# A change to a kernel

A Trainium2 kernel in Tile for eight cores. Each change is traced through the code before it is run; then its result is given, and at the end why.

## The inputs

From the reference program:

~~~python
D_MODEL = 1024
BATCH = 1
SEQ = 512
DEPTH = 1
D_MIX = D_MODEL
D_ATTN = D_MIX // 2
D_LRU = D_MIX - D_ATTN
HEAD_DIM = 64
N_ATTN_HEADS = D_ATTN // HEAD_DIM
N_LRU_BLOCKS = 8
LRU_BLOCK = D_LRU // N_LRU_BLOCKS
CONV_WIDTH = 4
RG_C = 8.0
MOBA_BLOCK = 256
MOBA_TOPK = 3
Q_CHUNK = 32
D_IN = 4 * D_ATTN + 2 * D_LRU
EPS = 1e-6
kernel_name = "hybrid_moba_rglru_adaln"
_drawn_inputs = setup_float32
def setup_float32(seed: int = 0) -> dict:
    key = jax.random.key(0)
    ks = jax.random.split(key, 20)
    f32 = jnp.float32
    L = DEPTH
    nrm = lambda k, shape, s: jax.random.normal(k, shape, f32) * s
    u = jax.random.uniform(ks[13], (L, D_LRU), f32, 0.9, 0.999)
    a0 = u ** (1.0 / RG_C)
    return {
        "x": jax.random.normal(ks[0], (BATCH, SEQ, D_MODEL), f32),
        "c": jax.random.normal(ks[1], (BATCH, D_MODEL), f32),
        "norm_w": 1.0 + nrm(ks[2], (L, D_MODEL), 0.05),
        "ada_w": nrm(ks[3], (L, D_MODEL, 3 * D_MODEL), D_MODEL ** -0.5),
        "ada_b": nrm(ks[4], (L, 3 * D_MODEL), 0.01),
        "w_in": nrm(ks[5], (L, D_MODEL, D_IN), D_MODEL ** -0.5),
        "conv_w": nrm(ks[6], (L, CONV_WIDTH, D_LRU), CONV_WIDTH ** -0.5),
        "conv_b": nrm(ks[7], (L, D_LRU), 0.01),
        "rg_a_w": nrm(ks[8], (L, N_LRU_BLOCKS, LRU_BLOCK, LRU_BLOCK), LRU_BLOCK ** -0.5),
        "rg_a_b": nrm(ks[9], (L, D_LRU), 0.01),
        "rg_x_w": nrm(ks[10], (L, N_LRU_BLOCKS, LRU_BLOCK, LRU_BLOCK), LRU_BLOCK ** -0.5),
        "rg_x_b": nrm(ks[11], (L, D_LRU), 0.01),
        "rg_lambda": jnp.log(a0) - jnp.log1p(-a0),
        "attn_out_norm_w": 1.0 + nrm(ks[14], (L, D_ATTN), 0.05),
        "lru_out_norm_w": 1.0 + nrm(ks[15], (L, D_LRU), 0.05),
        "w_out": nrm(ks[16], (L, D_MIX, D_MODEL), D_MIX ** -0.5),
        "final_norm_w": 1.0 + nrm(ks[17], (D_MODEL,), 0.05),
    }
def setup_float32(seed=0):
    import zlib
    import numpy as np
    out = dict(_drawn_inputs(seed))
    spreads = {}
    factors = {'ada_b': 4.631,
     'conv_b': 8.0,
     'rg_a_b': 59.939,
     'rg_x_b': 23.333,
     'attn_out_norm_w': 3.379,
     'lru_out_norm_w': 3.894}
    for name, (base, spread) in spreads.items():
        noise = np.random.default_rng([zlib.crc32(name.encode()), seed]).standard_normal(out[name].shape)
        drawn = base * np.exp(spread * noise) if base else spread * noise
        out[name] = __import__('jax').numpy.asarray(drawn.astype(out[name].dtype))
    for name, factor in factors.items():
        out[name] = (out[name] * factor).astype(out[name].dtype)
    return out
def setup_inputs():
    return {k: jnp.asarray(v).astype(jnp.bfloat16) for k, v in setup_float32(0).items()}
~~~

## The kernel

This version passes the check below.

~~~python
import numpy as np
import ml_dtypes
from contextlib import ExitStack
from concourse import mybir
import concourse.bass as bass
from concourse.libnrt import PhysicalAddress, get_dma_mask_from_physical, logical_to_physical_core_id
AL = mybir.AluOpType
AF = mybir.ActivationFunctionType
BF = mybir.dt.bfloat16
F32 = mybir.dt.float32
AX = mybir.AxisListType
R8 = ("core_a", "core_b", "hbm")
G = [list(range(8))]
NEG = -1.0e30
EPS = 1e-6
LNEXP = "natural_log_exp_and_others"
def input_shard_spec():
    return {
        "x": (None, R8, None),
        "c": (None, R8),
        "ada_w": (None, R8, None),
        "conv_w": (None, None, R8),
        "conv_b": (None, R8),
        "rg_a_w": (None, R8, None, None),
        "rg_x_w": (None, R8, None, None),
        "rg_a_b": (None, R8),
        "rg_x_b": (None, R8),
        "rg_lambda": (None, R8),
        "attn_out_norm_w": (None, R8),
        "lru_out_norm_w": (None, R8),
    }
def _alibi_rows():
    pos = np.arange(512)
    hi, lo = (pos // 256) * 256.0, pos % 256.0
    one = np.ones(512)
    aug = []
    for h in range(8):
        s = 2.0 ** -(h + 1)
        q = np.stack([one, one, -s * hi, -s * lo])
        k = np.stack([s * hi, s * lo, one, one])
        aug.append(np.stack([q, k], axis=1))
    return np.stack(aug).astype(ml_dtypes.bfloat16)
def _consts():
    p, c = np.arange(128)[:, None], np.arange(128)[None, :]
    mats = [p == c, p // 2 == c // 2, p % 64 == c % 64, p // 64 == c // 64]
    return np.concatenate([m.astype(np.float32) for m in mats], axis=1).astype(ml_dtypes.bfloat16)
def _masks():
    p, c = np.arange(128)[:, None], np.arange(128)[None, :]
    return np.concatenate([np.where(c <= p, 0.0, NEG), np.where(p <= c, 0.0, NEG)], axis=1).astype(ml_dtypes.bfloat16)
def kernel(tc, ins, outs):
    nc = tc.nc
    V, S, P, T, Y = nc.vector, nc.scalar, nc.gpsimd, nc.tensor, nc.sync
    out = outs[0]
    aug_d = nc.inline_tensor(_alibi_rows(), name="augtab")
    cst_d = nc.inline_tensor(_consts(), name="csttab")
    msk_d = nc.inline_tensor(_masks(), name="msktab")
    with ExitStack() as es:
        sb = es.enter_context(tc.sbuf_pool(name="sb", bufs=1))
        ps = es.enter_context(tc.psum_pool(name="ps", bufs=1))
        pid = Y.partition_id()
        es.enter_context(tc.manual_schedule())
        def st(shape, dt, name):
            return sb.tile(shape, dt, name=name)
        def pt_(shape, dt, name, tag):
            return ps.tile(shape, dt, name=name, tag=tag)
        xs = st([128, 512], BF, "xs")
        aw = [st([128, 2048], BF, "aw0"), st([128, 1024], BF, "aw2")]
        ccol = st([128, 1], BF, "ccol")
        XL, Q, K, ZA, ZL, VV = range(6)
        seg = {XL: 4, Q: 0, K: 1, ZA: 3, ZL: 5, VV: 2}
        wxl = st([128, 8, 64], BF, "wxl")
        wqq = st([128, 8, 64], BF, "wqq")
        wkk = st([128, 8, 64], BF, "wkk")
        wzz = st([128, 8, 128], BF, "wzz")
        wvv = st([128, 8, 64], BF, "wvv")
        wt = {XL: wxl[:], Q: wqq[:], K: wkk[:], ZA: wzz[:, :, 0:64], ZL: wzz[:, :, 64:128], VV: wvv[:]}
        qkT = st([68, 2, 512], BF, "qkT")
        qT, kT = qkT[:, 0], qkT[:, 1]
        sv0 = st([32, 128], BF, "sv0")
        sv1 = st([6, 128], BF, "sv1")
        sv2 = st([1, 128], BF, "sv2")
        rg = st([128, 192], BF, "rg")
        wo = [st([128, 2, 1024], BF, f"wo{i}") for i in range(4)]
        fnb = st([128, 512], BF, "fnb")
        xr = st([128, 512], BF, "xr")
        cst = st([128, 512], BF, "cst")
        ident, pair, pair64, bones = (cst[:, 128 * i:128 * i + 128] for i in range(4))
        msk = st([128, 256], BF, "msk")
        mq, mk = msk[:, 0:128], msk[:, 128:256]
        onesb = st([128, 128], BF, "onesb")
        wz = st([128, 512], BF, "wz")
        e1 = st([128, 8, 16], F32, "e1")
        e2 = st([128, 8, 8], F32, "e2")
        xg = [st([128, 8, 128], BF, f"xg{i}") for i in range(4)]
        yr = st([128, 8, 2, 64], BF, "yr")
        P.dma_start(out=cst[:], in_=cst_d[:, :])
        ces = ExitStack()
        cc = ces.enter_context(tc.collective(replica_groups=G, sems=7,
                                             shared_outs=[e1[:], e2[:], yr[:]] + [t[:] for t in xg]))
        wv = ins["w_in"][0].rearrange("(k p) (s h d) -> s h p k d", p=128, s=6, h=8)
        def load_wi(s):
            Y.dma_start(out=wt[s], in_=wv[seg[s]][bass.ds(pid, 1)][0])
        def dup(n):
            return ins[n][0:1, :].unsqueeze(1).to_broadcast([1, 2, 64])
        Y.dma_start(out=xs[:], in_=ins["x"][0].rearrange("t (h f) -> (t h) f", h=2))
        Y.dma_start(out=aw[0][:], in_=ins["ada_w"][0][:, 0:2048])
        for s in (XL, Q, K):
            load_wi(s)
        S.dma_start(out=ccol[:], in_=ins["c"][0].rearrange("(p o) -> p o", o=1))
        P.dma_start(out=sv0[24:32, :], in_=ins["norm_w"][0].rearrange("(g p) -> g p", p=128))
        S.preload_act_table_set(LNEXP)
        P.dma_start(out=sv0[0:24, :], in_=ins["ada_b"][0].rearrange("(g p) -> g p", p=128))
        P.dma_start(out=sv1[0:2, :], in_=ins["conv_w"][0].rearrange("(a b) d -> a (b d)", a=2))
        P.dma_start(out=rg[0:64, 0:64], in_=ins["rg_a_w"][0, 0])
        P.dma_start(out=rg[0:64, 64:128], in_=ins["rg_x_w"][0, 0])
        P.dma_start(out=sv1[5:6, :].rearrange("o (r d) -> o r d", r=2), in_=dup("rg_lambda"))
        for i, n in enumerate(["conv_b", "rg_a_b", "rg_x_b"]):
            Y.dma_start(out=sv1[2 + i:3 + i, :].rearrange("o (r d) -> o r d", r=2), in_=dup(n))
        V.memset(wz[:], 0.0)
        V.memset(onesb[:], 1.0)
        eps = st([128, 1], F32, "eps")
        V.memset(eps[:], EPS)
        x2 = st([128, 516], BF, "x2")
        V.memset(x2[:, 0:4], 0.0)
        vn = st([128, 4, 65], BF, "vn")
        V.memset(vn[:, :, 64:65], 1.0)
        wps = pt_([128, 512], F32, "wps", "b0")
        def warm(n, cols=512):
            for _ in range(n):
                T.matmul(wps[:, 0:cols], lhsT=wz[:, 0:128], rhs=wz[:, 0:cols], start=True, stop=True)
        warm(5)
        warm(1, 256)
        sq = st([128, 256], BF, "sq")
        sq2 = st([128, 256], BF, "sq2")
        xsb = st([128, 1], BF, "xsb")
        xsb2 = st([128, 1], BF, "xsb2")
        with nc.allow_low_precision(reason="sums of squares in bf16 feed a second accumulation in fp32"):
            V.scalar_tensor_tensor(sq[:], xs[:, 0:256], 1.0, xs[:, 0:256], op0=AL.mult, op1=AL.mult, accum_out=xsb[:, 0:1])
            S.activation(sq2[:], xs[:, 256:512], AF.Square, accum_out=xsb2[:])
        sps = pt_([128, 1], F32, "sps", "b1")
        T.matmul(sps[:], lhsT=pair, rhs=xsb[:], start=True, stop=False)
        T.matmul(sps[:], lhsT=pair, rhs=xsb2[:], start=False, stop=True)
        warm(5, 256)
        t1 = st([128, 1], F32, "t1")
        S.activation(t1[:], ccol[:], AF.Exp, scale=-1.0)
        rx = st([128, 1], F32, "rx")
        S.activation(rx[:], sps[:], AF.Ln, scale=1.0 / 1024, bias=eps[:])
        S.activation(rx[:], rx[:], AF.Exp, scale=-0.5)
        xh = st([128, 512], BF, "xh")
        V.tensor_scalar_mul(xh[:], xs[:], rx[:])
        V.tensor_scalar_add(t1[:], t1[:], 1.0)
        V.reciprocal(t1[:], t1[:])
        sc = st([128, 1], BF, "sc")
        V.tensor_mul(sc[:], t1[:], ccol[:])
        xht = [st([128, 2, 64], BF, f"xht{i}") for i in range(4)]
        xtp = [pt_([128, 2, 64, 2], BF, f"xtp{i}", t) for i, t in ((0, "b2"), (1, "b7"))]
        for q in range(4):
            T.transpose(xtp[q // 2][:, q % 2].rearrange("p t h -> p (t h)"), xh[:, 128 * q:128 * q + 128], ident)
        V.tensor_copy(xht[0][:], xtp[0][:, :, :, 0])
        S.copy(xht[1][:], xtp[1][:, :, :, 0])
        V.tensor_copy(xht[2][:], xtp[0][:, :, :, 1])
        S.copy(xht[3][:], xtp[1][:, :, :, 1])
        mps = pt_([128, 64], F32, "mps", "b3")
        for g in range(16):
            T.matmul(mps[:, g:g + 1], lhsT=aw[0][:, 128 * g:128 * g + 128], rhs=sc[:], start=True, stop=True)
        m1 = st([128, 16], F32, "m1")
        V.tensor_copy(m1[:], mps[:, 0:16])
        i1 = cc.remote_dma_broadcast_einops(e1[:], m1[:], remote_sem=cc.sems[0], repeat="R p f -> S p R f")
        i2 = [cc.remote_dma_broadcast_einops(xg[i][:], xht[i][:].rearrange("p q t -> p (q t)"),
                                             remote_sem=cc.sems[1 + i], repeat="R p f -> S p R f") for i in range(4)]
        cc.wait_inc(cc.sems[0], i1, acquire=[e1[:]])
        for i in range(4):
            cc.wait_inc(cc.sems[1 + i], i2[i], acquire=[xg[i][:]])
        svp = pt_([128, 40], BF, "svp", "b6")
        T.transpose(svp[:, 0:32], sv0[:], ident[0:32, 0:32])
        cv = st([128, 64], F32, "cv")
        V.tensor_copy(cv[:, 0:32], svp[:, 0:32])
        warm(8)
        S.copy(rg[64:128, 0:128], rg[0:64, 0:128])
        for h in range(2):
            P.tensor_copy(rg[64 * h:64 * h + 64, 128:192], ident[64 * h:64 * h + 64, 64 * h:64 * h + 64])
        lB = st([128, 192], BF, "lB")
        lA = st([128, 192], BF, "lA")
        md = st([128, 24], F32, "md")
        V.tensor_reduce(md[:, 0:16], e1[:].rearrange("p r g -> p g r"), axis=AX.X, op=AL.add)
        V.memset(wvv[0:1, 0:1, 0:1], 0.0)
        load_wi(VV)
        Y.dma_start(out=msk[:], in_=msk_d[:, :])
        Y.dma_start(out=qkT[64:68], in_=aug_d[bass.ds(pid, 1)][0])
        for i, n in enumerate(["attn_out_norm_w", "lru_out_norm_w"]):
            Y.dma_start(out=sv2[0:1, 64 * i:64 * i + 64], in_=ins[n][0:1, :])
        load_wi(ZA)
        load_wi(ZL)
        Y.dma_start(out=aw[1][:], in_=ins["ada_w"][0][:, 2048:3072])
        for q in range(4):
            for h in range(2):
                Y.dma_start(out=wo[q][64 * h:64 * h + 64],
                            in_=ins["w_out"][0][512 * h + 128 * q:512 * h + 128 * q + 128, :].rearrange("(r d) c -> d r c", d=64))
        for h in range(2):
            Y.dma_start(out=xr[64 * h:64 * h + 64, :], in_=ins["x"][0][:, 512 * h:512 * h + 512])
            Y.dma_start(out=fnb[64 * h:64 * h + 64, :],
                        in_=ins["final_norm_w"][512 * h:512 * h + 512].unsqueeze(0).to_broadcast([64, 512]))
        V.tensor_add(md[:, 0:16], md[:, 0:16], cv[:, 0:16])
        sca = st([128, 8], F32, "sca")
        V.scalar_tensor_tensor(sca[:], md[:, 8:16], 1.0, cv[:, 24:32], op0=AL.add, op1=AL.mult)
        hT = [st([128, 512], BF, f"hT{k}") for k in range(8)]
        def make_h(k, on_act):
            o = hT[k][:].rearrange("p (r t) -> p r t", r=8)
            i_ = xg[k // 2][:].rearrange("p r (k t) -> p r k t", k=2)[:, :, k % 2]
            if on_act:
                S.activation(o, i_, AF.Identity, scale=sca[:, k:k + 1], bias=md[:, k:k + 1])
            else:
                V.tensor_scalar(o, i_, sca[:, k:k + 1], md[:, k:k + 1], op0=AL.mult, op1=AL.add)
        for k in range(6):
            make_h(k, False)
        T.transpose(svp[:, 32:38], sv1[:], ident[0:6, 0:6])
        V.tensor_copy(cv[:, 40:46], svp[:, 32:38])
        cvb = st([128, 1], BF, "cvb")
        V.tensor_copy(cvb[:], cv[:, 42:43])
        for k in range(6, 8):
            make_h(k, False)
        ab = st([128, 1], F32, "ab")
        S.activation(ab[:], cv[:, 45:46], AF.Abs)
        S.activation(ab[:], ab[:], AF.Exp, scale=-1.0)
        S.activation(ab[:], ab[:], AF.Ln, bias=1.0)
        P.tensor_scalar(lB[:], rg[:], cv[:, 40:41], 1.0, op0=AL.mult, op1=AL.mult)
        P.tensor_scalar(lA[:], rg[:], cv[:, 41:42], 1.0, op0=AL.mult, op1=AL.mult)
        pxl = [pt_([128, 256], F32, f"pxl{i}", f"b{i}") for i in range(2)]
        pqq = pt_([128, 256], F32, "pqq", "b2")
        pkk = pt_([128, 256], F32, "pkk", "b4")
        gbp = pt_([128, 2], F32, "gbp", "b5")
        def proj(s, k):
            for i in range(2):
                dst = pxl[i] if s == XL else {Q: pqq, K: pkk}[s]
                T.matmul(dst[64 * i:64 * i + 64, :], lhsT=wt[s][:, k], rhs=hT[k][:, 256 * i:256 * i + 256],
                         start=(k == 0), stop=(k == 7))
        NQ = 4
        for k in range(8):
            proj(XL, k)
            if 1 <= k <= NQ:
                proj(Q, k - 1)
                proj(K, k - 1)
        for g in range(2):
            for h in range(2):
                T.matmul(gbp[64 * h:64 * h + 64, g:g + 1], lhsT=rg[0:64, 64 * g:64 * g + 64], rhs=cvb[0:64, :],
                         start=True, stop=True)
        for k in range(NQ, 7):
            proj(Q, k)
            proj(K, k)
        proj(K, 7)
        proj(Q, 7)
        mn = st([128, 1], F32, "mn")
        V.tensor_scalar(mn[:], cv[:, 45:46], -1.0, 0.0, op0=AL.mult, op1=AL.max)
        V.tensor_add(mn[:], mn[:], ab[:])
        n8 = st([128, 1], F32, "n8")
        V.tensor_copy(x2[0:64, 4:260], pxl[0][0:64, :])
        S.copy(x2[0:64, 260:516], pxl[1][64:128, :])
        V.tensor_copy(x2[64:128, 259:515], pxl[1][64:128, :])
        S.copy(x2[64:128, 3:259], pxl[0][0:64, :])
        V.tensor_scalar_mul(n8[:], mn[:], -8.0)
        ngb = st([128, 2], F32, "ngb")
        V.scalar_tensor_tensor(ngb[:], gbp[:], -1.0, cv[:, 43:45], op0=AL.mult, op1=AL.subtract)
        ogr = ([0, 1, 2], [4, 5, 6], [3, 7])
        og = [st([128, len(g), 512], BF, f"og{i}") for i, g in enumerate(ogr)]
        for t in og:
            P.memset(t[:], 0.0)
        vp = pt_([128, 4, 64], F32, "vp", "b0")
        def proj_v(j):
            for k in range(8):
                T.matmul(vp[:, j], lhsT=hT[k][:, 128 * j:128 * j + 128], rhs=wvv[:, k, :], start=(k == 0), stop=(k == 7))
        gp = [pt_([128, 256], F32, f"gp{g}", t) for g, t in enumerate(("b5", "b6", "b7"))]
        for g in range(3):
            for h in range(2):
                dst = gp[g][64 * h:64 * h + 64, :]
                T.matmul(dst, lhsT=lA[:, 64 * g:64 * g + 64], rhs=x2[:, 256 * h + 3:256 * h + 259], start=True, stop=False)
                T.matmul(dst, lhsT=lB[:, 64 * g:64 * g + 64], rhs=x2[:, 256 * h + 1:256 * h + 257], start=False, stop=True)
        V.tensor_copy(kT[0:64, 0:256], pkk[0:64, :])
        S.activation(qT[0:64, 256:512], pqq[64:128, :], AF.Copy, scale=0.125)
        V.tensor_copy(kT[0:64, 256:512], pkk[64:128, :])
        S.activation(qT[0:64, 0:256], pqq[0:64, :], AF.Copy, scale=0.125)
        svr = pt_([128, 1], F32, "svr", "b3")
        T.matmul(svr[:], lhsT=sv2[:], rhs=ident[0:1, 0:1], start=True, stop=True)
        V.tensor_copy(cv[:, 46:47], svr[:])
        eg = st([128, 2, 256], F32, "eg")
        S.activation(eg[:, 0], gp[0][:], AF.Exp, scale=-1.0, bias=ngb[:, 0:1])
        S.activation(eg[:, 1], gp[1][:], AF.Exp, scale=-1.0, bias=ngb[:, 1:2])
        S.activation(eg[:], eg[:], AF.Ln, bias=1.0)
        S.activation(eg[:, 0], eg[:, 0], AF.Exp, scale=-1.0)
        la = st([128, 256], F32, "la")
        S.activation(la[:], eg[:, 0], AF.Exp, scale=n8[:])
        S.activation(eg[:, 1], eg[:, 1], AF.Exp, scale=-1.0)
        nm = st([128, 4], F32, "nm")
        dg = st([128, 4, 128], BF, "dg")
        pt = st([128, 4, 4, 128], BF, "pt")
        stags = {3: "b1", 2: "b2", 1: "b4", 0: "b5"}
        ttags = {3: "b6", 2: "b1", 1: "b2", 0: "b4"}
        def scores(i):
            n = 128 * (i + 1)
            sp = pt_([128, 512], F32, f"sp{i}", stags[i])[:, 0:n]
            T.matmul(sp, lhsT=qT[:, 128 * i:128 * i + 128], rhs=kT[:, 0:n], start=True, stop=False)
            T.matmul(sp[:, n - 128:n], lhsT=ident, rhs=mq, start=False, stop=True)
            V.tensor_reduce(nm[:, i:i + 1], sp, axis=AX.X, op=AL.max, negate=True)
        def diag(i):
            V.tensor_scalar_mul(dg[:, i], ident, nm[:, i:i + 1])
        def scoresT(i):
            tp = pt_([128, 4, 128], F32, f"tp{i}", ttags[i])[:, 0:i + 1]
            T.matmul(tp, lhsT=onesb[:], rhs=dg[:, i].unsqueeze(1).to_broadcast([128, i + 1, 128]), start=True, stop=False)
            T.matmul(tp[:, i], lhsT=ident, rhs=mk, start=False, stop=False)
            for j in range(i + 1):
                T.matmul(tp[:, j], lhsT=kT[:, 128 * j:128 * j + 128], rhs=qT[:, 128 * i:128 * i + 128], start=False, stop=(j == i))
            S.activation(pt[:, i, 0:i + 1], tp, AF.Exp)
        ix = st([128, 256], F32, "ix")
        na2 = st([128, 256], F32, "na2")
        l1 = st([128, 256], F32, "l1")
        bb = st([128, 256], F32, "bb")
        hh = st([128, 256], F32, "hh")
        h0 = st([128, 1], F32, "h0")
        pz = pt_([128, 512], F32, "pz", "b3")
        zc = st([128, 512], BF, "zc")
        zl = st([64, 256], BF, "zl")
        zh = st([128, 512], BF, "zh")
        ez = st([128, 512], F32, "ez")
        sg = st([128, 512], BF, "sg")
        pay = st([128, 8, 2, 64], BF, "pay")
        def four(ap):
            return ap.rearrange("p (s t) -> p s t", s=4)
        P.tensor_mul(na2[:], la[:], la[:])
        proj_v(0)
        scores(3)
        diag(3)
        scores(2)
        scores(1)
        diag(2)
        scores(0)
        diag(1)
        diag(0)
        def proj_z(lo, hi):
            for k in range(lo, hi):
                for b in range(2):
                    T.matmul(pz[64 * b:64 * b + 64, :], lhsT=wt[(ZA, ZL)[b]][:, k], rhs=hT[k][:], start=(k == 0), stop=(k == 7))
        proj_z(0, 2)
        scoresT(3)
        S.activation(l1[:], na2[:], AF.Ln, scale=float(2.0 ** -23 - 1.0), bias=1.0)
        S.activation(l1[:], l1[:], AF.Exp, scale=0.5)
        V.scalar_tensor_tensor(ix[:], gp[2][:], cv[:, 42:43], eg[:, 1], op0=AL.add, op1=AL.mult)
        proj_z(2, 4)
        scoresT(2)
        proj_z(4, 8)
        S.activation(ez[:], pz[:], AF.Exp, scale=-1.0)
        S.activation(ez[:], ez[:], AF.Ln, bias=1.0)
        scoresT(1)
        scoresT(0)
        proj_v(1)
        proj_v(2)
        proj_v(3)
        V.tensor_mul(bb[:], l1[:], ix[:])
        V.tensor_tensor_scan(hh[0:64, :], la[0:64, :], bb[0:64, :], 0.0, op0=AL.mult, op1=AL.add)
        V.tensor_copy(h0[64:128, :], hh[0:64, 255:256])
        V.tensor_tensor_scan(hh[64:128, :], la[64:128, :], bb[64:128, :], h0[64:128, :], op0=AL.mult, op1=AL.add)
        V.tensor_scalar_mul(zc[:], pz[:], cv[:, 46:47])
        V.tensor_copy(zl[:], zc[64:128, 0:256])
        S.copy(vn[:, :, 0:64], vp[:])
        for h in range(2):
            hs = slice(64 * h, 64 * h + 64)
            P.tensor_mul(pay[64:128, 4 * h:4 * h + 4, 1], four(hh[hs, :]), four(hh[hs, :]))
        for h in range(2):
            hs = slice(64 * h, 64 * h + 64)
            P.tensor_mul(zh[64:128, 256 * h:256 * h + 256], zl[:] if h == 0 else zc[64:128, 256:512], hh[hs, :])
        S.activation(sg[:], ez[:], AF.Exp, scale=-1.0)
        wps1 = pt_([128, 512], F32, "wps1", "b3")
        def warm1(n, cols=512):
            for _ in range(n):
                T.matmul(wps1[:, 0:cols], lhsT=wz[:, 0:128], rhs=wz[:, 0:cols], start=True, stop=True)
        rc = st([128, 4, 1], F32, "rc")
        yq = st([128, 4, 64], BF, "yq")
        gza = st([64, 512], BF, "gza")
        pv = [pt_([128, 2, 65], F32, f"pv{h}", t) for h, t in ((0, "b7"), (1, "b5"))]
        yt = [pt_([64, 256], BF, f"yt{h}", ("b6", "b1")[h]) for h in range(2)]
        def attn_out(h):
            for i in (2 * h + 1, 2 * h):
                for j in range(i + 1):
                    T.matmul(pv[h][:, i % 2], lhsT=pt[:, i, j], rhs=vn[:, j], start=(j == 0), stop=(j == i))
            V.reciprocal(rc[:, 2 * h:2 * h + 2], pv[h][:, :, 64:65])
            V.tensor_mul(yq[:, 2 * h:2 * h + 2], pv[h][:, :, 0:64], rc[:, 2 * h:2 * h + 2].to_broadcast([128, 2, 64]))
        def attn_t(h):
            for i in (2 * h + 1, 2 * h):
                T.transpose(yt[h][:, 128 * (i % 2):128 * (i % 2) + 128], yq[:, i], ident)
        mps2 = pt_([128, 8], F32, "mps2", "b4")
        for g in range(8):
            T.matmul(mps2[:, g:g + 1], lhsT=aw[1][:, 128 * g:128 * g + 128], rhs=sc[:], start=True, stop=True)
        m2 = st([128, 8], F32, "m2")
        S.copy(m2[:], mps2[:])
        i3 = cc.remote_dma_broadcast_einops(e2[:], m2[:], remote_sem=cc.sems[5], repeat="R p f -> S p R f")
        attn_out(1)
        attn_out(0)
        warm1(3)
        attn_t(1)
        attn_t(0)
        warm1(2)
        V.tensor_mul(gza[:], zc[0:64, :], sg[0:64, :])
        V.tensor_mul(pay[64:128, :, 0], zh[64:128, :].rearrange("p (s t) -> p s t", s=8),
                     sg[64:128, :].rearrange("p (s t) -> p s t", s=8))
        for h in (1, 0):
            V.tensor_mul(pay[0:64, 4 * h:4 * h + 4, 0], four(yt[h][:]), four(gza[:, 256 * h:256 * h + 256]))
            S.activation(pay[0:64, 4 * h:4 * h + 4, 1], four(yt[h][:]), AF.Square)
        i1 = cc.remote_dma_broadcast_einops(yr[:].rearrange("p s a t -> p s (a t)"), pay[:].rearrange("p s a t -> p s (a t)"),
                                            remote_sem=cc.sems[6], rearrange="R p S f -> S p R f")
        cc.wait_inc(cc.sems[5], i3, acquire=[e2[:]])
        gm = st([128, 8], F32, "gm")
        gmb = st([128, 8], BF, "gmb")
        V.tensor_reduce(gm[:], e2[:].rearrange("p r g -> p g r"), axis=AX.X, op=AL.add)
        V.tensor_add(gmb[:], gm[:], cv[:, 16:24])
        gtp = pt_([8, 128], BF, "gtp", "b2")
        T.transpose(gtp[:], gmb[:], ident)
        gts = st([8, 128], BF, "gts")
        V.tensor_copy(gts[:], gtp[:])
        gbb = pt_([128, 4, 128], F32, "gbb", "b7")
        for m in range(8):
            hf = m // 4
            T.matmul(gbb[64 * hf:64 * hf + 64, m % 4], lhsT=ident[0:8, m:m + 1].to_broadcast([8, 64]), rhs=gts[:], start=True, stop=True)
        gb = st([128, 512], BF, "gb")
        S.copy(gb[:], gbb[:].rearrange("p m c -> p (m c)"))
        cc.wait_inc(cc.sems[6], i1, acquire=[yr[:]])
        ces.close()
        warm1(4)
        ssp = pt_([128, 64], F32, "ssp", "b0")
        for r in range(8):
            T.matmul(ssp[:], lhsT=bones, rhs=yr[:, r, 1], start=(r == 0), stop=(r == 7))
        rs = st([128, 64], F32, "rs")
        S.activation(rs[:], ssp[:], AF.Ln, scale=1.0 / 512, bias=eps[:])
        rsb = st([128, 64], BF, "rsb")
        S.activation(rsb[:], rs[:], AF.Exp, scale=-0.5)
        yn = st([128, 8, 64], BF, "yn")
        V.tensor_mul(yn[:], yr[:, :, 0], rsb[:].unsqueeze(1).to_broadcast([128, 8, 64]))
        zp = [pt_([128, n], F32, f"zp{i}", t) for i, (n, t) in enumerate(((256, "b2"), (128, "b6"), (128, "b5")))]
        zcol = [slice(0, 256), slice(256, 384), slice(384, 512)]
        def out_proj(c):
            for r in range(8):
                for hf in range(2):
                    T.matmul(zp[c][64 * hf:64 * hf + 64, :], lhsT=yn[:, r],
                             rhs=wo[r // 2][:, r % 2, 512 * hf + zcol[c].start:512 * hf + zcol[c].stop], start=(r == 0), stop=(r == 7))
        for c in range(3):
            out_proj(c)
        z1 = st([128, 512], BF, "z1")
        z = st([128, 512], BF, "z")
        zq = st([128, 512], BF, "zq")
        zss = st([128, 3], BF, "zss")
        zf = st([128, 512], BF, "zf")
        for c in range(3):
            cs = zcol[c]
            V.tensor_mul(z1[:, cs], zp[c][:], gb[:, cs])
            V.tensor_add(z[:, cs], z1[:, cs], xr[:, cs])
            with nc.allow_low_precision(reason="sums of squares in bf16 feed a second accumulation in fp32"):
                S.activation(zq[:, cs], z[:, cs], AF.Square, accum_out=zss[:, c:c + 1])
        V.tensor_mul(zf[:], z[:], fnb[:])
        zsp = pt_([128, 1], F32, "zsp", "b1")
        for c in range(3):
            T.matmul(zsp[:], lhsT=pair64, rhs=zss[:, c:c + 1], start=(c == 0), stop=(c == 2))
        rz = st([128, 1], F32, "rz")
        S.activation(rz[:], zsp[:], AF.Ln, scale=1.0 / 1024, bias=eps[:])
        S.activation(rz[:], rz[:], AF.Exp, scale=-0.5)
        of = st([128, 512], BF, "of")
        V.tensor_scalar_mul(of[:], zf[:], rz[:])
        with tc.collective(replica_groups=G, shared_outs=[t[:] for t in og], sems=3) as cc:
            for arm in tc.SwitchCoreId([mybir.EngineType.Pool]):
                rank = arm.logical % 8
                phys = [logical_to_physical_core_id(arm.logical - rank + r, arm.node_id_4) for r in range(8)]
                root = PhysicalAddress.from_phys(phys[0], node_id=arm.node_id_4)
                masks = [get_dma_mask_from_physical(p, phys[0]) for p in phys]
                (n,) = [i for i, g in enumerate(ogr) if rank in g]
                cc.remote_dma(og[n][:, ogr[n].index(rank)], of[:], remote_sem=cc.sems[n], pid=root.pnc,
                              routing_id=root.rid, dma_engine_mask=masks[rank])
                if rank == 0:
                    for i, g in enumerate(ogr):
                        cc.wait_inc(cc.sems[i], sum(bin(masks[r]).count("1") for r in g), acquire=[og[i][:]])
        ov = out[0].rearrange("(r t) (h f) -> h t r f", r=8, h=2)
        for i, g in enumerate(ogr):
            for h in range(2):
                Y.dma_start(out=ov[h][:, g[0]:g[-1] + 1:g[1] - g[0]], in_=og[i][64 * h:64 * h + 64])
~~~

## The check

Each version is built for the chip and then run in the instruction-level simulator with its race detector on. The run must end, and the outputs must be finite and agree with the reference within bounds. A version can fail by a data race, a semaphore race, a deadlock, NaN or inf, wrong values, a read of memory that it has not written, or a refusal by the build. The simulator fills memory that was never written with NaN and refuses most reads of bytes that still belong to an earlier tile. Tile gives a tile its slot at its first write; tiles of one tag take their slots in the order in which the code first writes them, while other ready work may be reordered; a deadlock over slots is found when the kernel is built. The race detector takes semaphore waits and drains, with what follows from them, as order. Queue order serves between TensorE's matmuls and transposes, except in the row-tile case below; on another engine it does not order a compute instruction's write after an earlier compute instruction's read, whatever the distance. It also counts as data races, when nothing orders them, two engines on one PSUM bank and 32-partition quadrant, reads included; two matmuls from different row tiles of one tiling mode into one bank and quadrant; and two Pool instructions in which different Q7 cores both read or both write the same 16 partitions, the cores being counted from each operand's start partition. A wait on an engine's compute instruction covers its earlier compute instructions. Most reads of SBUF or PSUM bytes last written under another tensor's name are refused, padding included.

## Change 1, to the kernel above

~~~diff
--- before.py
+++ after.py
@@ -362,11 +362,11 @@
         S.copy(vn[:, :, 0:64], vp[:])
         for h in range(2):
             hs = slice(64 * h, 64 * h + 64)
-            P.tensor_mul(pay[64:128, 4 * h:4 * h + 4, 1], four(hh[hs, :]), four(hh[hs, :]))
+            P.tensor_mul(zh[64:128, 256 * h:256 * h + 256], zl[:] if h == 0 else zc[64:128, 256:512], hh[hs, :])
+        S.activation(sg[:], ez[:], AF.Exp, scale=-1.0)
         for h in range(2):
             hs = slice(64 * h, 64 * h + 64)
-            P.tensor_mul(zh[64:128, 256 * h:256 * h + 256], zl[:] if h == 0 else zc[64:128, 256:512], hh[hs, :])
-        S.activation(sg[:], ez[:], AF.Exp, scale=-1.0)
+            S.activation(pay[64:128, 4 * h:4 * h + 4, 1], four(hh[hs, :]), AF.Square)
         wps1 = pt_([128, 512], F32, "wps1", "b3")
         def warm1(n, cols=512):
             for _ in range(n):
@@ -374,14 +374,12 @@
         rc = st([128, 4, 1], F32, "rc")
         yq = st([128, 4, 64], BF, "yq")
         gza = st([64, 512], BF, "gza")
-        pv = [pt_([128, 2, 65], F32, f"pv{h}", t) for h, t in ((0, "b7"), (1, "b5"))]
+        pv = pt_([128, 4, 65], F32, "pv", "b5")
         yt = [pt_([64, 256], BF, f"yt{h}", ("b6", "b1")[h]) for h in range(2)]
         def attn_out(h):
             for i in (2 * h + 1, 2 * h):
                 for j in range(i + 1):
-                    T.matmul(pv[h][:, i % 2], lhsT=pt[:, i, j], rhs=vn[:, j], start=(j == 0), stop=(j == i))
-            V.reciprocal(rc[:, 2 * h:2 * h + 2], pv[h][:, :, 64:65])
-            V.tensor_mul(yq[:, 2 * h:2 * h + 2], pv[h][:, :, 0:64], rc[:, 2 * h:2 * h + 2].to_broadcast([128, 2, 64]))
+                    T.matmul(pv[:, i], lhsT=pt[:, i, j], rhs=vn[:, j], start=(j == 0), stop=(j == i))
         def attn_t(h):
             for i in (2 * h + 1, 2 * h):
                 T.transpose(yt[h][:, 128 * (i % 2):128 * (i % 2) + 128], yq[:, i], ident)
@@ -393,6 +391,8 @@
         i3 = cc.remote_dma_broadcast_einops(e2[:], m2[:], remote_sem=cc.sems[5], repeat="R p f -> S p R f")
         attn_out(1)
         attn_out(0)
+        V.reciprocal(rc[:], pv[:, :, 64:65])
+        V.tensor_mul(yq[:], pv[:, :, 0:64], rc[:].to_broadcast([128, 4, 64]))
         warm1(3)
         attn_t(1)
         attn_t(0)
@@ -401,8 +401,8 @@
         V.tensor_mul(pay[64:128, :, 0], zh[64:128, :].rearrange("p (s t) -> p s t", s=8),
                      sg[64:128, :].rearrange("p (s t) -> p s t", s=8))
         for h in (1, 0):
+            S.activation(pay[0:64, 4 * h:4 * h + 4, 1], four(yt[h][:]), AF.Square)
             V.tensor_mul(pay[0:64, 4 * h:4 * h + 4, 0], four(yt[h][:]), four(gza[:, 256 * h:256 * h + 256]))
-            S.activation(pay[0:64, 4 * h:4 * h + 4, 1], four(yt[h][:]), AF.Square)
         i1 = cc.remote_dma_broadcast_einops(yr[:].rearrange("p s a t -> p s (a t)"), pay[:].rearrange("p s a t -> p s (a t)"),
                                             remote_sem=cc.sems[6], rearrange="R p S f -> S p R f")
         cc.wait_inc(cc.sems[5], i3, acquire=[e2[:]])
@@ -422,25 +422,27 @@
         S.copy(gb[:], gbb[:].rearrange("p m c -> p (m c)"))
         cc.wait_inc(cc.sems[6], i1, acquire=[yr[:]])
         ces.close()
-        warm1(4)
-        ssp = pt_([128, 64], F32, "ssp", "b0")
+        warm1(5)
+        ssp = pt_([128, 2], F32, "ssp", "b0")
         for r in range(8):
-            T.matmul(ssp[:], lhsT=bones, rhs=yr[:, r, 1], start=(r == 0), stop=(r == 7))
-        rs = st([128, 64], F32, "rs")
+            T.matmul(ssp[:], lhsT=yr[:, r, 1].unsqueeze(1).to_broadcast([128, 2, 64]), rhs=bones[:, 0:128:64],
+                     start=(r == 0), stop=(r == 7))
+        rs = st([128, 2], F32, "rs")
         S.activation(rs[:], ssp[:], AF.Ln, scale=1.0 / 512, bias=eps[:])
-        rsb = st([128, 64], BF, "rsb")
-        S.activation(rsb[:], rs[:], AF.Exp, scale=-0.5)
-        yn = st([128, 8, 64], BF, "yn")
-        V.tensor_mul(yn[:], yr[:, :, 0], rsb[:].unsqueeze(1).to_broadcast([128, 8, 64]))
-        zp = [pt_([128, n], F32, f"zp{i}", t) for i, (n, t) in enumerate(((256, "b2"), (128, "b6"), (128, "b5")))]
+        S.activation(rs[:], rs[:], AF.Exp, scale=-0.5)
         zcol = [slice(0, 256), slice(256, 384), slice(384, 512)]
-        def out_proj(c):
+        za = [pt_([128, 256], F32, f"za{i}", t) for i, t in enumerate(("b1", "b2", "b4"))]
+        zb = [pt_([128, 256], F32, f"zb{i}", t) for i, t in enumerate(("b5", "b6", "b7"))]
+        for c in range(3):
+            lo, hi = zcol[c].start, zcol[c].stop
             for r in range(8):
                 for hf in range(2):
-                    T.matmul(zp[c][64 * hf:64 * hf + 64, :], lhsT=yn[:, r],
-                             rhs=wo[r // 2][:, r % 2, 512 * hf + zcol[c].start:512 * hf + zcol[c].stop], start=(r == 0), stop=(r == 7))
-        for c in range(3):
-            out_proj(c)
+                    for b, dst in enumerate((za[c], zb[c])):
+                        bs = slice(64 * b, 64 * b + 64)
+                        T.matmul(dst[64 * hf:64 * hf + 64, 0:hi - lo], lhsT=yr[bs, r, 0],
+                                 rhs=wo[r // 2][bs, r % 2, 512 * hf + lo:512 * hf + hi], start=(r == 0), stop=(r == 7))
+        uL = st([128, 512], F32, "uL")
+        u = st([128, 512], BF, "u")
         z1 = st([128, 512], BF, "z1")
         z = st([128, 512], BF, "z")
         zq = st([128, 512], BF, "zq")
@@ -448,12 +450,15 @@
         zf = st([128, 512], BF, "zf")
         for c in range(3):
             cs = zcol[c]
-            V.tensor_mul(z1[:, cs], zp[c][:], gb[:, cs])
+            n = cs.stop - cs.start
+            S.activation(uL[:, cs], zb[c][:, 0:n], AF.Copy, scale=rs[:, 1:2])
+            V.scalar_tensor_tensor(u[:, cs], za[c][:, 0:n], rs[:, 0:1], uL[:, cs], op0=AL.mult, op1=AL.add)
+            V.tensor_mul(z1[:, cs], u[:, cs], gb[:, cs])
             V.tensor_add(z[:, cs], z1[:, cs], xr[:, cs])
             with nc.allow_low_precision(reason="sums of squares in bf16 feed a second accumulation in fp32"):
                 S.activation(zq[:, cs], z[:, cs], AF.Square, accum_out=zss[:, c:c + 1])
         V.tensor_mul(zf[:], z[:], fnb[:])
-        zsp = pt_([128, 1], F32, "zsp", "b1")
+        zsp = pt_([128, 1], F32, "zsp", "b0")
         for c in range(3):
             T.matmul(zsp[:], lhsT=pair64, rhs=zss[:, c:c + 1], start=(c == 0), stop=(c == 2))
         rz = st([128, 1], F32, "rz")
~~~

### Trace

1. The diff, hunk by hunk.
 - Hunk 1: the squares into `pay[64:128, .., 1]` move from Pool to ScalarE as `AF.Square`; the two Pool `zh` products come first; `sg` falls between.
 - Hunk 2: `pv` becomes one tile `[128, 4, 65]` F32, tag b5, instead of two on b7 and b5; the reciprocal and the product leave `attn_out`.
 - Hunk 3: one reciprocal into `rc` and one product into `yq` after both halves.
 - Hunk 4: `AF.Square` of `yt[h]` goes before the VectorE product.
 - Hunk 5: `warm1(5)`; `ssp` `[128, 2]` on b0; `rs` `[128, 2]`; `rsb` and `yn` go; `zp` becomes `za` (b1, b2, b4) and `zb` (b5, b6, b7), with K=64 matmuls from `yr` itself; new `uL`, `u`.
 - Hunk 6: combination of `za` and `zb`; `zsp` moves from b1 to b0.

2. Hunk 1, operands. For h=0 the input is `hh[0:64]` and the output `pay[64:128, 0:4, 1]`, 4×64 elements each. ScalarE already moves partitions 0-63 to 64-127 with `S.copy(x2[64:128, 3:259], pxl[0][0:64, :])`. h=1 stays on 64-127. Input order (s t) gives token 64s+t, so the data match the removed lines. Square is already used in this kernel beside Ln and Exp.

3. Does dropping the Pool squares expose a Q7 conflict? The Pool instruction before `zh` is now `P.tensor_mul(na2...)`, where partitions 64-127 belong to cores 4-7, while `zh` with operands starting at 64 uses cores counted from 64. `zh` reads `hh`, written by the scans, which read `bb`, which reads `l1`, which ScalarE makes from `na2`. Hence Pool's wait on VectorE follows completion of `na2`. Between the two `zh` products, h=0 reads 0-63 and writes 64-127; h=1 reads and writes 64-127. All starts are 0 or 64 with 64 partitions, so where both write 64-127 the same cores do it, and the reads are of different partitions. No pair of cores clashes.

4. Can the ScalarE queue now block itself? Its order is `vn` copy, `sg`, two squares, `m2`. The squares wait on the scans; the scans wait on `l1` and `ix`, whose ScalarE inputs were issued earlier. VectorE's `zc` needs `pz` and `cv`. TensorE's `mps2` needs `aw[1]`, `sc` and b4, whose last holder `tp0` is read by an earlier exp. No edge points backward from a later ScalarE instruction.

5. Hunks 2 and 3. `pv` takes 4×65×4 = 1040 bytes, within one 2 KiB bank. Order of groups: i=3 (j 0..3), i=2 (j 0..2), i=1 (j 0..1), i=0 (j 0). Does `start=True` of i=2 spoil i=3? The Trainium skill's PSUM page says `first_mm` clears the bits over the bank, not the data; group 3 is already complete and never accumulates again, so its sums stand. Groups are never open together.

6. VectorE now reads `pv[:, :, 64:65]` as [128,4,1] into `rc[:]`, also [128,4,1], and then multiplies `[128,4,64]` by the broadcast `rc`. Only one tensor input is in PSUM. Both reads come after the last matmul, so no TensorE write shares b5 with a reader. `yq` is filled in all four rows before `attn_t(1)`. b5's earlier holder `sp0` was read by the `nm` reduction. b7 goes from `gp2` straight to `gbb`, after `ix` has read `gp2`.

7. Hunk 4: ScalarE and VectorE both read `yt[h]` in one bank. Tile serialises a same-bank pair of two engines within a tensor, now in the order square then product. VectorE waits for ScalarE for h=1, then for h=0; ScalarE waits only on the transposes. That is one-directional.

8. Hunk 5, `ssp`. lhsT is `yr[:, r, 1]` repeated twice, so M=128 with row m = token m%64. rhs is columns 0 and 64 of `bones`; `p // 64 == c // 64` makes column 0 one for p<64 and column 64 one for p≥64. Thus `ssp[m, 0]` sums the 512 attention squares and `ssp[m, 1]` the LRU squares over r=0..7. K=128, N=2, fp32, 8 bytes. Zero-step stationary operands are in use at `ident[0:8, m:m+1].to_broadcast([8, 64])`; the extra free dim is an ordinary access-pattern dim. b0's earlier holder `vp` was read by the `vn` copy.

9. The output matmuls. For c=0, r=0, hf=0: b=0 uses partitions 0-63 of `yr` and `wo` into `za0[0:64, 0:256]` on b1; b=1 uses partitions 64-127 into `zb0[0:64, 0:256]` on b5. For r=3: `wo[1][bs, 1, ..]`. Last, c=2, r=7, hf=1: columns 896:1024, destinations `[64:128, 0:128]` on b4 and b7. Do two row tiles meet in one bank? Row 0 always writes b1, b2, b4, and row 64 always b5, b6, b7. The two `hf` groups lie in different quadrants, so interleaved starts touch different zero regions.

10. Who held those banks before? b1 `yt1` and b6 `yt0` (both read for `pay`), b2 `gtp` (`gts` copy), b4 `mps2` (`m2` copy), b5 `pv`, b7 `gbb` (`gb` copy). Each has a reader on another engine issued earlier, so the row-64 writes rest on a semaphore and not on queue order. Eight tags still cover the eight banks, with `wps1` on b3.

11. Is the algebra kept? Normalisation multiplies each token by its own rs, and token is the output partition (64hf + t). Attention times `rs[:, 0]` plus LRU times `rs[:, 1]` equals the old sum over normalised rows. The output-norm weights are already in `zc` through `cv[:, 46:47]`. Rounding of `yn` disappears and rounding of `u` replaces it; size is comparable.

12. Hunk 6. ScalarE reads `zb[c]` with a per-partition fp32 scale into `uL` in F32; VectorE reads `za[c]` with pointer `rs[:, 0:1]` and `uL`: one PSUM tensor, legal. For c=1, n=128 and only columns 0:128, the written ones, are read. ScalarE and VectorE are on different banks for every c. While c=0 is read on b1 and b5, TensorE writes b2/b6 and later b4/b7. `zsp` on b0 comes after the Ln that read `ssp`. Every name read has a written source: `rs`, `uL`, `u`, `gb`, `xr`.

13. Weighing. No step ended in a fault. The riskiest new access is the row-64 matmul stream into `zb` beside row-0 matmuls, closed by `for b, dst in enumerate((za[c], zb[c]))` with disjoint tags. Residual doubt lies in the builder's acceptance of the two-dim broadcast stationary operand and of `AF.Copy` with a pointer scale. The forecast is a pass.

Verdict before the run: it passes the check (chance of passing: 87 in 100).

### Result

The version was refused by the build.

~~~text
AssertionError: matmul: the stationary operand (lhsT) lowers to [[1024, 128], [0, 2], [1, 64]], which must be a [K, M] pattern with exactly one free dimension (got 3 dims including the partition dim); slice or rearrange lhsT so its free dims merge (the compiler back end: "RHS AP can only have one free dimension")
~~~

## Why change 1 failed

Another version passed the same check. Against the failing version:

~~~diff
--- before.py
+++ after.py
@@ -425,8 +425,8 @@
         warm1(5)
         ssp = pt_([128, 2], F32, "ssp", "b0")
         for r in range(8):
-            T.matmul(ssp[:], lhsT=yr[:, r, 1].unsqueeze(1).to_broadcast([128, 2, 64]), rhs=bones[:, 0:128:64],
-                     start=(r == 0), stop=(r == 7))
+            for hf in range(2):
+                T.matmul(ssp[64 * hf:64 * hf + 64, :], lhsT=yr[:, r, 1], rhs=bones[:, 0:128:64], start=(r == 0), stop=(r == 7))
         rs = st([128, 2], F32, "rs")
         S.activation(rs[:], ssp[:], AF.Ln, scale=1.0 / 512, bias=eps[:])
         S.activation(rs[:], rs[:], AF.Exp, scale=-0.5)
~~~

The build stops at the stationary operand of the rewritten `ssp` matmul: `lhsT=yr[:, r, 1].unsqueeze(1).to_broadcast([128, 2, 64])`. `yr` is `[128, 8, 2, 64]`, so its partition row is 8×2×64 = 1024 elements. Selecting `[:, r, 1]` leaves one free dimension of step 1 and count 64. `unsqueeze(1)` with the broadcast puts a dimension of step 0 and count 2 in front of it. The operand therefore lowers to `[[1024, 128], [0, 2], [1, 64]]`, exactly the pattern in the message.

The two free dimensions cannot merge: one dimension of 128 elements would need an outer step of 64, and the step is 0. The rule that decides is stated by the message: lhsT must be a `[K, M]` pattern with exactly one free dimension.

The repair issues two matmuls per `r`, each with `lhsT=yr[:, r, 1]`, one free dimension of 64, into `ssp[64 * hf:64 * hf + 64, :]`. Both halves receive the same token sums, as the broadcast intended, so it cures the fault. The two `start=(r == 0)` groups lie in different 32-partition quadrants, which the Trainium skill's PSUM page calls independent.

On a chip. The build refuses this version, so no program exists and nothing reaches a chip.

The trace in hindsight. Step 8 went wrong. It noted that lhsT is repeated twice and accepted this with "the extra free dim is an ordinary access-pattern dim", with no rule behind that sentence. Its precedent, `ident[0:8, m:m+1].to_broadcast([8, 64])`, does not carry over: that operand stretches a dimension of size 1 to 64 and has a single free dimension of step 0, whereas the new one has two. The other broadcast, `dg[:, i].unsqueeze(1).to_broadcast([128, i + 1, 128])`, is on the moving side, `rhs`.

The printed code gave a warning: each passing lhsT is a plain slice or has one free dimension, and the new line alone adds a second that does not merge. Step 13 named this operand as residual doubt, yet ranked the row-64 matmuls above it and forecast a pass. The arithmetic of step 8 about what `ssp` sums stands, since the repaired version computes the same sums and passes.

To carry over. When a change broadcasts or reshapes a matmul's stationary operand, write out its lowered [step, count] list and check that the free dimensions merge into one. A precedent with a single zero-step dimension, or on the moving operand, does not cover two.
